# Two-layer transformer with sparse and forgetting attention and 32-expert routing

A Trainium2 kernel in Tile, and a series of changes to it. Each change is traced through the code, then its result is given.

For each of two layers the kernel runs an attention mixer and then a mixture of 32 experts over 512 tokens, with self.x held in SBUF as four token tiles of 128. The expert loop works on pairs of experts: rows are gathered by indirect DMA, up(e) and down(e) run on TensorE with weights streamed through the ring, down_out writes split rows Y, and places builds the one-hot matrices ST that scatter multiplies with Y so that add_to_x can add the product to self.x. Experts with more than 64 tokens are finished by overflow, a For_i loop whose trip count is read at run time. In the expert part the PSUM banks come from tag "up" with two slots and tag "b" with six. Semaphores and slot reuse follow from the tracked accesses of each tile, and the matmuls wrapped in pe are also kept in program order.

## The inputs

The reference program's inputs, by name, type and shape:

~~~text
x: float32 [1, 512, 1024]
c: float32 [1, 1024]
norm1_g: float32 [2, 1024]
norm2_g: float32 [2, 1024]
ada_w: float32 [2, 1024, 6144]
ada_b: float32 [2, 6144]
w_in: float32 [2, 1024, 2844]
b_forget: float32 [2, 4]
cmp_pos_k: float32 [2, 32, 64]
cmp_w1_k: float32 [2, 2048, 128]
cmp_w2_k: float32 [2, 128, 64]
cmp_pos_v: float32 [2, 32, 64]
cmp_w1_v: float32 [2, 2048, 128]
cmp_w2_v: float32 [2, 128, 64]
out_norm_g: float32 [2, 1024]
w_out: float32 [2, 1024, 1024]
router_group_w: float32 [2, 1024, 4]
router_group_b: float32 [2, 4]
router_expert_w: float32 [2, 1024, 32]
router_expert_b: float32 [2, 32]
expert_w1: float32 [2, 32, 1024, 512]
expert_w3: float32 [2, 32, 1024, 512]
expert_w2: float32 [2, 32, 512, 1024]
final_g: float32 [1024]
~~~

## The kernel

This version passes the check below. Parts that the changes do not touch are left out, as marked.

~~~python
import math
from contextlib import ExitStack
import numpy as np
import concourse.bass as bass
import concourse.tile as tile
from concourse import mybir
from concourse.bass import ds
F32 = mybir.dt.float32
F32R = mybir.dt.float32r
BF = mybir.dt.bfloat16
I32 = mybir.dt.int32
AF = mybir.ActivationFunctionType
OP = mybir.AluOpType
AX = mybir.AxisListType.X
PSUM = bass.MemoryType.PSUM
D, S, L = 1024, 512, 2
NE, DE = 32, 512
EPS = 1e-6
NEG = -1e30
NK = D // 128
NT = S // 128
THETA = 500000.0
LOG_EXP = "natural_log_exp_and_others"
C_ID, C_SEL, C_PM, C_VALID, C_ONE, C_IOTA, C_I16, C_TOK, C_PART, CF_W = 0, 128, 129, 130, 131, 132, 197, 213, 217, 218
NOWHERE = 4096.0
R_COS, R_SIN, R_CCOS, R_CSIN, R_W = 0, 512, 1024, 1088, 1152
# ... lines 27 to 29 left out
MOD = {"sh1": 0, "sc1": 1, "g1": 2, "sh2": 3, "sc2": 4, "g2": 5}
def constants():
# ... lines 32 to 36 left out
    def tables(pos):
        ang = pos.astype(np.float32)[None, :] * inv[d % 8].astype(np.float32)[:, None]
        c, s = np.cos(ang), np.sin(ang)
        c[d >= 16] = 1.0
        s[d < 8] *= -1
        s[d >= 16] = 0.0
        return c, s
    tab = np.zeros((128, R_W), np.float32)
    tab[:, R_COS:R_COS + 512], tab[:, R_SIN:R_SIN + 512] = tables(np.arange(512))
    end = np.tile(np.arange(32) * 16 + 31, 2)
# ... lines 47 to 74 left out
HELD = 2
FREED = "r0 r2 r1 r5 t0 t1 r4 r3"
PT_K = 0, 1024, 1792, 2304
PT_W = 2560
BUFS = {"L": 10, "B": 4, "v": 1, "W": 8, "P": 4, "o": 6, "us": 4}
ROT = [i ^ 8 if i < 16 else i for i in range(32)]
ORDER = (
# ... lines 82 to 84 left out
UNITS = ("sb", "nsa", "fox")
LAST = (3, 2, 1, 0)
XTP = "pj"
MIX = "tab W o P us sm ss v cp cpt ada_s PT PTs"
class K:
    def __init__(self, ctx, tc, a, taps=None, layers=(0, 1), moe=True):
# ... lines 91 to 93 left out
        self.P = ctx.enter_context(tc.tile_pool(name="persist", bufs=1))
        self.R = ctx.enter_context(tc.tile_pool(name="rows", bufs=1, space=bass.MemoryType.DRAM))
        self.free = ["ring"] * RING
        self.ring = ctx.enter_context(tc.tile_pool(name="ring", bufs=RING))
# ... lines 98 to 120 left out
    def loads(self, l):
        st = [s for s in self.steps(l) if s != ("lead", 1)]
        if ("lead", 0) in st:
            st.remove(("lead", 0))
            st.insert(4, ("v", 2))
        return st
# ... lines 127 to 170 left out
    def pump(self):
        wait = False
        for x in list(self.todo):
            key, src, shape = x
# ... lines 175 to 178 left out
            if slot is None:
                if own:
                    return
                wait = True
            elif own or not wait:
                self.todo.remove(x)
                self.free.remove(slot)
                self.load(slot, key, src, shape)
    def load(self, slot, key, src, shape):
        x = self.slot(slot, shape, "ring_" + "_".join(map(str, key)))
        load = self.nc.sync.dma_start(out=x, in_=src)
        if self.stay:
            self.tc.keep_in_program_order(load)
        self.tiles[key] = x, slot
        return load
    def early(self, behind=None):
# ... lines 195 to 203 left out
        for s in slots:
            i = next(i for i, x in enumerate(self.todo) if (x[0] == once[s] if s in once else x[0] not in once.values()))
            load = self.load(s, *self.todo.pop(i))
            if behind is not None:
                self.tc.add_manual_dep(load.ins, behind.ins.name, mybir.DependencyInfo(
                    mybir.DependencyClass.Sync, mybir.DependencyReason.DATA), reason="behind the first tokens")
        self.stay = False
    def slot(self, slot, shape, name):
        pool, n = {"ring": (self.ring, RING), "B": (self.P, BUFS["B"])}.get(slot) or ((self.T if slot[0] == "t" else self.M), 1)
        return pool.tile(shape, F32, name=name, tag=slot, bufs=n)
    def get(self, *key):
        if key not in self.tiles:
            self.pump()
        return self.tiles[key][0]
    def done(self, *key):
        slot = self.tiles.pop(key)[1]
        if slot[0] != "t":
            self.free.append(slot)
        self.pump()
    def tap(self, name, ap):
        if name in self.taps:
            self.nc.sync.dma_start(out=self.taps[name], in_=ap)
    def ev(self, out, in_):
        self.flip ^= 1
        if self.flip:
            self.nc.scalar.copy(out, in_)
        else:
            self.nc.vector.tensor_copy(out, in_)
    def split(self, hi, lo, x, he=None, le=None):
        (he or self.nc.scalar.copy)(hi, x)
        (le or self.nc.vector).tensor_sub(lo, x, hi)
    def t4(self, tag, shape, dt, name):
        return (self.P if tag == "L" else self.M).tile(shape, dt, name=name, tag=tag, bufs=BUFS[tag])
    def bank(self, name="bank"):
        if self.nb == 8:
            tag = "up" if name == "up" else "b"
        else:
            tag = "T" if name in ("T", "Sc", "hn", "lg", "cmp_p", "cmp_q", "cmp_r") else "pj"
        return self.ps.tile([128, 512], F32, name=name, tag=tag, bufs={"b": 6, "up": 2, "T": 2, "pj": 2}[tag])
    def banks2(self, name):
        return self.ps.tile([128, 2, 512], F32, name=name, tag="S", bufs=2)
    def run(self):
# ... lines 246 to 248 left out
        self.cT = P.tile([128, NK], F32, name="cT")
        nc.gpsimd.dma_start(out=self.cT, in_=a["c"])
        self.x = P.tile([128, NT, D], F32, name="x")
        self.cf = P.tile([128, CF_W], F32, name="cf")
# ... lines 253 to 256 left out
        self.sa = P.tile([128, L, A_W], F32, name="sa")
        nc.gpsimd.dma_start(out=self.sa, in_=a["sa"])
        self.consts()
        self.mods = {l: P.tile([128, 32], F32, name=f"mods{l}") for l in self.layers}
        for l in self.layers:
            self.layer = l
            with ExitStack() as c:
                self.M = c.enter_context(self.tc.tile_pool(name=f"mix{l}", bufs=1, reuse_waits="tile"))
                self.ps = c.enter_context(self.tc.tile_pool(name=f"mps{l}", bufs=1, space=PSUM, reuse_waits="tile"))
                self.nb = 4
                self.mixer()
            if self.moe_on:
                with ExitStack() as c:
                    self.M = c.enter_context(self.tc.tile_pool(name=f"moe{l}", bufs=1, reuse_waits="tile"))
                    self.ps = c.enter_context(self.tc.tile_pool(name=f"eps{l}", bufs=1, space=PSUM, reuse_waits="tile"))
# ... lines 272 to 275 left out
    def consts(self):
        nc, P, a = self.nc, self.P, self.a
        self.ones_bf = P.tile([128, 128], BF, name="ones_bf")
        nc.vector.memset(self.ones_bf, 1.0)
        self.ident = self.cf[:, C_ID:C_ID + 128]
        self.eps = P.tile([128, 1], F32, name="eps")
        nc.vector.memset(self.eps, EPS)
        e = P.tile([128, NK], F32, name="silu_e")
# ... lines 284 to 287 left out
    def late(self):
        nc, P, a = self.nc, self.P, self.a
        load = lambda out, in_: self.tc.keep_in_program_order(nc.sync.dma_start(out=out, in_=in_))
        self.cbf = P.tile([128, B_BLK], BF, name="cbf")
        self.cr = P.tile([128, CB_W - B_BLK], F32R, name="cr")
# ... lines 293 to 299 left out
    def rows(self, l, load=None):
        self.gr = self.P.tile([128, 512], F32, name="gr", tag="gr", bufs=1)
        for i in range(4):
            (load or self.nc.gpsimd.dma_start)(out=self.gr[32 * i:32 * i + 1, :], in_=self.a["adag"][l, i:i + 1, :])
    def smalls(self, l, load=None):
        load = load or self.nc.gpsimd.dma_start
        load(out=self.tab, in_=self.a["tab"])
        load(out=self.sm, in_=self.a["sm"][l])
    def ada(self, l, nm, c, how):
        nc = self.nc
        self.ada_flush()
        s = self.M.tile([128, 512], F32, name="ada_s", tag="ada_s", bufs=1)
# ... lines 312 to 342 left out
    def ada_flush(self):
        if self.pend:
            for f in self.bits:
                f()
            self.bits = []
            self.ada_sum(*self.pend)
            self.pend = None
# ... lines 350 to 370 left out
    def gate_rows(self, l, g, out):
        for c in range(2):
            i = 32 * ({"g1": 0, "g2": 2}[g] + c)
            p = self.bank("gb_p")
            self.nc.tensor.matmul(p, self.cf[i:i + 1, C_SEL:C_SEL + 1].to_broadcast([1, 128]), self.gr[i:i + 1, :], start=True, stop=True,
                                  tile_position=(i, 0))
            if g == "g1":
                self.ev(out[:, 512 * c:512 * c + 512], p)
            else:
                for b in range(2):
                    self.nc.scalar.copy(out[64 * b:64 * b + 64, b ^ c, :], p[64 * b:64 * b + 64, :])
    def rstd(self, t, junk, table=False):
        nc = self.nc
        ss = self.M.tile([128, 2], F32, name="ss", bufs=4)
        nc.scalar.activation(junk, self.x[:, t, :], AF.Square, accum_out=ss[:, 0:1])
        if table:
            self.tc.keep_in_program_order(nc.scalar.preload_act_table_set(LOG_EXP))
        nc.scalar.activation(ss[:, 1:2], ss[:, 0:1], AF.Ln, scale=1.0 / D, bias=self.eps)
        nc.scalar.activation(ss[:, 1:2], ss[:, 1:2], AF.Exp, scale=-0.5)
        return ss[:, 1:2]
    def add_to_x(self, p, t, c):
        x = self.x[:, t, 512 * c:512 * c + 512]
        self.nc.vector.tensor_add(x, x, p)
    def mixer(self):
# ... lines 395 to 399 left out
        for tag in MIX.split():
            if tag == "tab":
                self.tab = self.M.tile([128, R_W], F32, name="tab")
            elif tag == "sm":
                self.sm = self.M.tile([128, SM_W], F32, name="sm")
            else:
                n, b = {"cp": (128, 2), "cpt": (512, 1), "PTs": (PT_W, 1), "W": (512, BUFS["W"]), "P": (D, BUFS["P"]),
                        "v": (D, 1), "o": (512, BUFS["o"]), "us": (512, BUFS["us"]), "ss": (2, 4), "PT": (512, 2), "ada_s": (512, 1)}[tag]
                self.M.tile([128, n], F32, name="place", tag=tag, bufs=b)
# ... lines 409 to 435 left out
    def half(self, f):
        def go(*a):
            k = f.__name__, a
            if k not in self.halves:
                self.halves[k] = f(*a)
            next(self.halves[k], None)
        return go
    def go_on(self):
        todo, self.later = self.later, []
        for f in todo:
            f()
    def ln1(self, l):
# ... lines 448 to 451 left out
        hs = [self.P.tile([128, 2, 2, 512], F32R, name=f"h{k}", tag="B", bufs=BUFS["B"]) for k in range(NK // 2)]
# ... lines 453 to 458 left out
        def norm(pr):
            for t in (2 * pr, 2 * pr + 1):
                n1[t] = self.t4("P", [128, D], F32, "nrm")
                r = self.rstd(t, n1[t], first and t == 0)
                nc.vector.tensor_scalar_mul(n1[t], self.x[:, t, :], r)
        def turn(pr, kh):
            r = slice(256 * pr, 256 * pr + 256)
            for c in range(2):
# ... lines 467 to 472 left out
                for j, k in enumerate(ks):
                    A, B = mods[:, 8 + k:9 + k], mods[:, k:k + 1]
# ... lines 475 to 490 left out
    def us(self, shape=(128, 512), dt=F32):
        return self.M.tile(list(shape), dt, name="us", bufs=BUFS["us"])
    def split_qk(self, l, c, s, he=None, le=None):
        w = self.get("wqk", l, c)[:, s]
        parts = []
        for h in range(2):
            wh = self.t4("W", [128, 4, 128], F32R, "wh")
            wl = self.t4("W", [128, 4, 128], F32R, "wl")
            self.split(wh, wl, w[:, 4 * h:4 * h + 4, :], he=he, le=le or (self.nc.vector if l == self.layers[0] and c > 5 else self.nc.gpsimd))
            parts.append((wh, wl))
        if s:
            self.done("wqk", l, c)
        return parts
# ... lines 504 to 593 left out
    def gates(self, l):
# ... lines 595 to 603 left out
        g = M.tile([n, 512], F32, name="gT", tag="PT", bufs=2)
        nc.scalar.copy(g, p[:n, :])
        self.later.append(lambda: self.gates_end(g, n))
    def gates_end(self, g, n):
# ... lines 608 to 611 left out
        self.gp1 = M.tile([128, NT, 24], F32, name="gp1")
# ... lines 613 to 615 left out
        f, e = M.tile([4, 512], F32, name="fx", tag="PT", bufs=2), self.us((4, 512))
# ... lines 617 to 623 left out
        self.fr = self.P.tile([128, 512], F32R, name="fr", bufs=1)
# ... lines 625 to 628 left out
    def compress(self, l):
        nc, M, sm = self.nc, self.M, self.sm
        X = [self.t4("L", [128, 4, 8, 32], F32, f"X{h}") for h in range(2)]
# ... lines 632 to 648 left out
        e = M.tile([128, 128], F32, name="cmp_e", tag="cp", bufs=2)
# ... lines 650 to 655 left out
        h = M.tile([128, 128], F32, name="cmp_h", tag="cp", bufs=2)
# ... lines 657 to 666 left out
        u = M.tile([128, 64], F32, name="cmp_u")
        nc.scalar.copy(u, r[:, 0:64])
        self.cv = M.tile([128, 2, 64], F32, name="cv")
        nc.vector.tensor_copy(self.cv, r[:, 64:192].rearrange("p (g d) -> p g d", g=2))
        rot = M.tile([128, 64], F32, name="cmp_rot")
# ... lines 672 to 675 left out
        self.ck = M.tile([128, 2, 64], F32R, name="ck")
# ... lines 677 to 682 left out
    def scores(self, s, i, q, k, mask, fox=None):
        nc = self.nc
        n = 128 * (i + 1)
        for j, (x, y) in enumerate(((0, 0), (0, 1), (1, 0))):
# ... lines 687 to 689 left out
            if j == 0:
                for b in range(2):
                    nc.tensor.matmul(s[:, b, n - 128:n], self.cbf[:, B_ID:B_ID + 128], self.cbf[:, mask:mask + 128],
                                     start=False, stop=False, skip_group_check=True)
                    if fox is not None:
                        o = B_FOX - B_BLK + fox + b
                        nc.tensor.matmul(s[:, b, :n], self.cr[:, o:o + 1].to_broadcast([128, 128]), self.fr[:, :n],
                                         start=False, stop=False)
    def transposed(self, p, i, o):
        pt = self.bank("T")
        n = 128 * (i + 1)
        for kt in range(i + 1):
            self.nc.tensor.transpose(pt[:, 128 * kt:128 * kt + 128], p[:, 128 * kt:128 * kt + 128], self.ident)
        self.ev(o[:, :n], pt[:, :n])
        return o
    def softmax(self, s, i, gate=None):
        nc, M = self.nc, self.M
        n = 128 * (i + 1)
        m = M.tile([128, 4], F32, name="sm_m", bufs=4)
# ... lines 709 to 719 left out
    def units(self, us, score, out):
        pend, last = [], None
        for u in us:
            s = self.banks2("S")
            todo, self.later = self.later, []
            p = score(s, *u)
            for f in todo:
                f()
            if last is not None:
                last()
                last = None
            while len(pend) > (0 if u[0] == 3 else 1):
                assert last is None
                last = out(*pend.pop(0))
            pend.append((s, p) + u)
            yield
        while pend or last is not None:
            self.go_on()
            if last is not None:
                last()
            last = out(*pend.pop(0)) if pend else None
            yield
    def turned(self, p, i, pts):
# ... lines 743 to 752 left out
    def summed(self, pts, v, more=None):
        o = self.bank("O")
        for kt in range(NT):
            n = 128 * (NT - kt)
            for b in range(2):
                self.nc.tensor.matmul(o[64 * b:64 * b + 64, 128 * kt:512], v(kt, b), pts[:, PT_K[kt] + n * b:PT_K[kt] + n * b + n],
                                      start=kt == 0, stop=kt == NT - 1 and more is None, skip_group_check=True,
                                      tile_position=(0, 64 * b))
        if more is not None:
            more(o)
        return o
    def stream(self):
        return self.M.tile([128, PT_W], F32, name="PTs", tag="PTs", bufs=1)
    def weighted(self, s, p, i, v, pts):
        pts = [self.transposed(p[:, b, :], i, pts[b]) for b in range(2)]
        for kt in range(i + 1):
            for b in range(2):
                self.nc.tensor.matmul(s[64 * b:64 * b + 64, 0, 0:128], v(kt, b), pts[b][:, 128 * kt:128 * kt + 128],
                                      start=kt == 0, stop=kt == i, skip_group_check=True, tile_position=(0, 64 * b))
        return s[:, 0, 0:128]
    def nsa(self, l):
        nc, M = self.nc, self.M
        cmp, o, pts = {}, {}, {}
        def score(s, pr, i, j):
            if pr % 2 == 0 and j == 0:
                if i == 0:
                    cmp[0] = M.tile([128, 512], F32, name="cpt", tag="cpt", bufs=1)
                self.nsa_cmp(pr, i, cmp[0])
            self.scores(s, i, self.Q[pr // 2, pr % 2], self.Kt[3, j], B_CAU)
            g = 6 * pr + 1 + j
            return self.softmax(s, i, self.gp1[:, i, g:g + 4:3])
        def out(s, p, pr, i, j):
            v = lambda kt, b: self.V[0][:, kt, 128 * j + 64 * b:128 * j + 64 * b + 64]
            cs = cmp[0]
            def compressed(O, r):
                for b in range(2):
                    h = 32 * (2 * (pr % 2) + b)
                    nc.tensor.matmul(O[64 * b:64 * b + 64, :], self.cv[h:h + 32, b, :], cs[h:h + 32, r],
                                     start=False, stop=True, skip_group_check=True, tile_position=(h, 64 * b))
            if pr < 3:
                if i == 0:
# ... lines 794 to 798 left out
                def end():
                    if j == 0:
                        o[0] = self.o32()
                        nc.scalar.copy(o[0], self.summed(pt, v, lambda O: compressed(O, slice(0, 512))))
                    else:
                        nc.vector.tensor_add(o[0], o[0], self.summed(pt, v))
                        self.head_norm(o[0], pr)
                return end
            if i == LAST[0] and j == 0:
                o[0] = self.O[3] = self.o32()
                pts[0] = self.stream().rearrange("p (n q) -> p n q", q=512)
            r = slice(128 * i, 128 * i + 128)
            c = o[0][:, r]
            O = self.weighted(s, p, i, v, [pts[0][:, 2 * j + b] for b in range(2)])
# ... lines 813 to 819 left out
    def nsa_cmp(self, pr, i, out):
        nc, M = self.nc, self.M
        s = self.bank("Sc")
        for b in range(2):
            q = self.Q[pr // 2, b]
            for j, (x, y) in enumerate(((0, 0), (0, 1), (1, 0))):
                nc.tensor.matmul(s[:, 64 * b:64 * b + 64], q[:, x, 128 * i:128 * i + 128], self.ck[:, y, :],
                                 start=b == 0 and j == 0, stop=False, skip_group_check=True)
        nc.tensor.matmul(s[:, :128], self.cbf[:, B_ID:B_ID + 128],
                         self.cbf[:, None, B_CMP + 32 * i:B_CMP + 32 * i + 32].to_broadcast([128, 4, 32]),
                         start=False, stop=True, skip_group_check=True)
        s3 = s[:, :128].rearrange("p (h n) -> p h n", h=4)
        m = M.tile([128, 8], F32, name="cm", bufs=2)
        nc.vector.tensor_reduce(m[:, 0:4], s3, AX, OP.max)
        p = M.tile([128, 4, 32], F32, name="cp", bufs=2)
# ... lines 835 to 842 left out
        def end():
            t = self.bank("T")
            nc.tensor.transpose(t[:, :128], p.rearrange("p h n -> p (h n)"), self.ident)
            nc.vector.tensor_copy(out[:, 128 * i:128 * i + 128], t[:, :128])
# ... lines 847 to 856 left out
            def end():
                o = self.o32()
                self.nc.scalar.copy(o, self.summed(pt, lambda kt, b: v[:, kt, 128 * pr + 64 * b:128 * pr + 64 * b + 64]))
                self.head_norm(o, c + pr)
            return end
        return out
    def fox(self, l):
        def score(s, pr, i):
            self.scores(s, i, self.Q[4, pr], self.Kt[5, pr], B_CAU, fox=2 * pr)
            return self.softmax(s, i)
        return self.units([(pr, i) for pr in range(2) for i in range(NT)], score, self.pair_out(4))
# ... lines 868 to 886 left out
    def o32(self):
        return self.t4("o", [128, 512], F32, "o32")
    def head_norm(self, o, pr):
        nc, M = self.nc, self.M
        sq = M.tile([128, 512], F32, name="sq", tag="PT", bufs=2)
# ... lines 892 to 894 left out
        def end():
            p = self.bank("hn")
            for j in range(2):
                nc.tensor.matmul(p, self.cr[:, 0:128], hl[:, j, :], start=j == 0, stop=j == 1)
            nc.scalar.activation(sq, p, AF.Ln, bias=self.eps)
            nc.scalar.activation(sq, sq, AF.Exp, scale=-0.5)
            g = self.sm[:, S_ON + pr:S_ON + pr + 1]
            nc.vector.scalar_tensor_tensor(o, o, g, sq, op0=OP.mult, op1=OP.mult)
            self.tap(f"o{pr}", o)
            self.O[pr] = o
# ... lines 905 to 924 left out
    def split_o(self, k):
        oh = self.t4("L", [128, 2, 512], F32R, f"oh{k}")
        self.split(oh[:, 0, :], oh[:, 1, :], self.O[k])
        return oh
    def out_proj(self, l, ks):
        oh, parts = self.ready[ks]
        for k in ks:
            if k not in oh:
                oh[k] = self.split_o(k)
        for c in range(2):
            for t in range(NT):
                self.out_tile(t, c, oh, parts)
            yield
    def wo_parts(self, w):
        x = self.t4("W", [128, 512], F32R, "woh"), self.t4("W", [128, 512], F32R, "wol")
        self.split(*x, w, le=self.nc.gpsimd)
        return x
    def tail(self, l, n):
        if n not in self.tails:
            self.tails[n] = self.tail_steps(l, n)
        next(self.tails[n], None)
    def tail_steps(self, l, n):
# ... lines 947 to 966 left out
        for c in range(2):
            p = self.bank("po")
            nc.tensor.matmul(p, o, w[:, 512 * c:512 * c + 512], start=True, stop=True)
            self.add_to_x(p, i, c)
        if self.moe_on:
            yield
# ... lines 973 to 977 left out
    def out_tile(self, t, c, oh, parts):
        nc = self.nc
        p = self.bank("po")
        for n, k in enumerate(oh):
            for i, (x, y) in enumerate(((0, 0), (1, 0), (0, 1))):
                nc.tensor.matmul(p, oh[k][:, x, 128 * t:128 * t + 128], parts[k, c][y], start=n == 0 and i == 0,
                                 stop=n == len(oh) - 1 and i == 2)
        self.add_to_x(p, t, c)
    def router(self, l):
        nc, sm, mods = self.nc, self.sm, self.mods[l]
# ... lines 988 to 996 left out
    def moe(self):
# ... lines 998 to 1000 left out
        self.gb = self.M.tile([128, 2, 512], F32, name="gb2")
        for tag, shape in (("F", [128, 512]), ("sil", [128, 4, 64]), ("hT", [128, 4, 64])):
            self.M.tile(shape, F32, name="place", tag=tag, bufs=2)
        with self.tc.tile_pool(name=f"two{l}", bufs=1, reuse_waits="tile") as self.T:
# ... lines 1005 to 1011 left out
        with self.tc.tile_pool(name=f"rest{l}", bufs=1, reuse_waits="tile") as self.N:
# ... lines 1013 to 1031 left out
    def moe_parts(self, l, n):
        t = LAST[n]
        nx = self.nx.pop(t)
        self.nc.scalar.activation(nx, self.x[:, t, :], AF.Copy, scale=self.rs[t])
        self.nc.scalar.dma_start(out=self.rows_n[128 * t:128 * t + 128, :], in_=nx)
    def route_start(self):
        sc = lambda name, *shape: self.P.tile([128] + list(shape), F32, name=name)
        self.nx, self.rs = {}, {}
        self.rows_n = self.R.tile([S, D], F32, name=f"rows{self.layer}")
        self.lo = sc("lo", NT, 36)
        self.desc = sc("desc", 32)
        self.nc.vector.tensor_scalar(self.desc, self.cf[:, C_IOTA:C_IOTA + 32], -1.0, 32.0, op0=OP.mult, op1=OP.add)
        self.rg, self.rv, self.rk = sc("rg", NT), sc("rv", NT, 8), sc("rk", NT, 8)
        r4 = self.P.tile([128, 4, NT, 32], F32, name="r4", tag="fr", bufs=1)
        self.key, self.rank, self.wt, self.roh = r4[:, 0], r4[:, 1], r4[:, 2], r4[:, 3]
        self.sel = self.P.tile([128, NT, 32], BF, name="selb")
        self.cnt = sc("cnt", 32)
    def route_tile(self, t):
        nc = self.nc
# ... lines 1051 to 1065 left out
    def route(self):
        nc, M, sel = self.nc, self.M, self.sel
        sc = lambda name, *shape: M.tile([128] + list(shape), F32, name=name)
        p = self.bank("rank")
        for t in range(NT):
            us = [u for u in LAST if u <= t]
            for u in us:
                lhs = self.cbf[:, B_LT:B_LT + 128] if u == t else self.ones_bf
                nc.tensor.matmul(p[:, 32 * t:32 * t + 32], lhs, sel[:, u, :], start=t == 0, stop=u == us[-1],
                                 skip_group_check=True)
        for u in range(NT):
            nc.tensor.matmul(p[:, 128:160], self.ones_bf, sel[:, u, :], start=False, stop=u == NT - 1,
                             skip_group_check=True)
        nc.vector.scalar_tensor_tensor(self.rank, p[:, :128].rearrange("p (t e) -> p t e", t=NT), 1.0, sel,
                                       op0=OP.add, op1=OP.mult)
        nc.scalar.copy(self.cnt, p[:, 128:160])
        self.tap("rank", self.rank)
    def shares(self):
        nc = self.nc
        sc = lambda name, *shape: self.M.tile([128] + list(shape), F32, name=name)
        dg, d, e = sc("dg", NT, 4), sc("ld4", NT, 32), self.rv[:, :, 1:2]
        sg, r = sc("sg", NT, 1), sc("rr", NT, 1)
        keep = self.tc.keep_in_program_order
        keep(nc.vector.tensor_sub(dg, self.lo[:, :, :4], self.rg[:, :, None].to_broadcast([128, NT, 4])))
        keep(nc.vector.tensor_sub(e, e, self.rv[:, :, 0:1]))
        nc.scalar.activation(dg, dg, AF.Exp)
        nc.scalar.activation(e, e, AF.Exp)
# ... lines 1093 to 1101 left out
    def places(self):
        nc = self.nc
        q = self.bank("rankT")
        for t in range(NT):
            nc.tensor.transpose(q[0:32, 128 * t:128 * t + 128], self.rank[:, t, :], self.ident)
        self.rankT = self.N.tile([32, 512], F32R, name="rankT")
        nc.vector.tensor_copy(self.rankT, q[0:32, :])
    def chunks(self):
        nc, N, cf, cnt = self.nc, self.N, self.cf, self.cnt
        sc = lambda name, *shape: N.tile([128] + list(shape), F32, name=name)
        thr = sc("thr", 7)
        nc.vector.tensor_scalar_mul(thr, cf[:, C_IOTA + 1:C_IOTA + 8], 64.0)
        gt = N.tile([128, 32, 7], F32, name="gt", tag="us", bufs=BUFS["us"])
        nc.vector.tensor_tensor(gt, cnt[:, :, None].to_broadcast([128, 32, 7]), thr[:, None, :].to_broadcast([128, 32, 7]),
                                op=OP.is_gt)
        ex = sc("ex", 32)
        nc.vector.tensor_reduce(ex, gt, AX, OP.add)
        end = sc("end", 32)
        one = sc("one", 32)
        nc.vector.memset(one, 1.0)
        nc.vector.tensor_tensor_scan(end, one, ex, 0.0, OP.mult, OP.add)
        le = N.tile([128, 16, 32], F32, name="le", tag="us", bufs=BUFS["us"])
        i16 = cf[:, C_I16:C_I16 + 16]
        nc.vector.tensor_tensor(le, end[:, None, :].to_broadcast([128, 16, 32]), i16[:, :, None].to_broadcast([128, 16, 32]),
                                op=OP.is_le)
        ce, cs = sc("ce", 16), sc("cs", 16)
        nc.vector.tensor_reduce(ce, le, AX, OP.add)
        nc.vector.tensor_mul(le, le, ex[:, None, :].to_broadcast([128, 16, 32]))
        nc.vector.tensor_reduce(cs, le, AX, OP.add)
        nc.vector.tensor_sub(cs, i16, cs)
        self.cbase = sc("cbase", 16)
        nc.vector.tensor_scalar(self.cbase, cs, 64.0, 65.0, op0=OP.mult, op1=OP.add)
        nc.vector.tensor_scalar_min(ce, ce, 31.0)
        self.ci = N.tile([128, 17], I32, name="ci")
        nc.vector.tensor_copy(self.ci[:, 0:16], ce)
        nc.vector.tensor_copy(self.ci[:, 16:17], end[:, 31:32])
    def experts(self, l):
        nc, M = self.nc, self.M
        mods = self.mods[l][:, 16:32]
        G, XE, U, F, H, Y, ST = {}, {}, {}, {}, {}, {}, {}
        XR = [self.t4("L", [128, D], F32, f"xr{b}") for b in range(2)]
        small = self.t4("L", [128, 256], F32, "small")
        SC = small[:, 0:32]
        pieces = self.t4("L", [128, NT, 16, 8], BF, "pieces")
        index = M.tile([128, 16], I32, name="index")
# ... lines 1147 to 1150 left out
        nc.vector.tensor_copy(pieces[:, :, :, 1:2], self.cf[:, C_PART:C_PART + 1, None, None].to_broadcast([128, NT, 16, 1]))
        pe = self.tc.keep_in_program_order
        def tokens():
            wt = self.wt.rearrange("p t (e c) -> p t e c", c=2)
            rest = small[:, 128:256].rearrange("p (t e c) -> p t e c", t=NT, c=2)
            for i in range(3):
                x = pieces[:, :, :, 2 + 2 * i:4 + 2 * i]
                nc.vector.tensor_copy(x, wt if i == 0 else rest)
                if i < 2:
                    nc.vector.tensor_sub(rest, wt if i == 0 else rest, x)
        def onehot(pr):
            G[pr] = M.tile([128, NT, 2, 64], BF, name="G", tag="G", bufs=3)
            nc.vector.tensor_tensor(G[pr], self.rank[:, :, 2 * pr:2 * pr + 2, None].to_broadcast([128, NT, 2, 64]),
                                    self.cf[:, None, None, C_IOTA + 1:C_IOTA + 65].to_broadcast([128, NT, 2, 64]), op=OP.is_equal)
        def locate(pr, a=0, b=8):
            p = self.bank("wc")
            for t in LAST:
                pe(nc.tensor.matmul(p[:, a:b], G[pr][:, t].rearrange("p e s -> p (e s)"), pieces[:, t, pr, a:b],
                                    start=t == LAST[0], stop=t == LAST[-1]))
            if a == 0:
# ... lines 1171 to 1175 left out
        def gather(pr):
            return nc.gpsimd.indirect_dma_start(out=XR[pr % 2], out_offset=None, in_=self.rows_n[:, :],
                                                in_offset=bass.IndirectOffsetOnAxis(ap=index[:, pr:pr + 1], axis=0),
                                                bounds_check=S - 1, oob_is_err=False)
        def turn(pr, h):
            if h == 0:
                XE[pr] = self.t4("L", [128, NK, 128], F32, "xeT")
            p = self.bank("xg")
            for k in range(4):
                pe(nc.tensor.transpose(p[:, 128 * k:128 * k + 128], XR[pr % 2][:, 512 * h + 128 * k:512 * h + 128 * k + 128],
                                       self.ident))
            for i in range(4):
# ... lines 1188 to 1190 left out
        def up(e):
            pr, o = divmod(e, 2)
            p = U[e] = self.bank("up")
            for h in range(4):
                w = self.get("w13", l, e, h)
                for kk in range(2):
                    k = 2 * h + kk
                    for b in range(2):
                        pe(nc.tensor.matmul(p[64 * b:64 * b + 64, :], XE[pr][:, k, 64 * o:64 * o + 64], w[:, b if o else 1 - b, kk, :],
                                            start=k == 0, stop=k == 7, skip_group_check=True, tile_position=(0, 64 * b)))
                self.done("w13", l, e, h)
            if e == 0:
# ... lines 1203 to 1205 left out
            F[e] = M.tile([128, 512], F32, name="F", tag="F", bufs=2)
            nc.scalar.activation(F[e], p, AF.Copy, scale=SC[:, e:e + 1])
        def act(e):
            p = self.bank("fT")
            for f in range(4):
                pe(nc.tensor.transpose(p[:, 128 * f:128 * f + 128], F[e][:, 128 * f:128 * f + 128], self.ident))
            p3 = p.rearrange("p (f s) -> p f s", f=4)
            s = M.tile([128, 4, 64], F32, name="sil", tag="sil", bufs=2)
            a, b = (0, 64) if e % 2 else (64, 0)
            nc.scalar.activation(s, p3[:, :, a:a + 64], AF.Silu)
            H[e] = M.tile([128, 4, 64], F32, name="hT", tag="hT", bufs=2)
            nc.vector.tensor_mul(H[e], s, p3[:, :, b:b + 64])
        def down(e, then=None):
            p = self.bank("down")
            pr, o = divmod(e, 2)
            if o == 0:
                Y[pr] = [self.t4("L", [128, 2, 512], F32R, nm) for nm in ("Yh", "Yl")]
            for f in range(4):
                w = self.get("w2", l, e, f // 2)
                for b in range(2):
                    c = b ^ o
                    pe(nc.tensor.matmul(p[64 * b:64 * b + 64, :], H[e][:, f, :], w[:, f % 2, 512 * c:512 * c + 512],
                                        start=f == 0, stop=f == 3, skip_group_check=True, tile_position=(0, 64 * b)))
                if f % 2:
                    self.done("w2", l, e, f // 2)
                if f == 0 and then is not None:
                    act(then)
            return p
        def down_out(e, p):
            pr, o = divmod(e, 2)
            y = self.N.tile([128, 512], F32, name="us", bufs=BUFS["us"])
            nc.vector.tensor_mul(y, p, self.gb[:, o, :])
            for b in range(2):
                r, c = slice(64 * b, 64 * b + 64), b ^ o
                self.split(Y[pr][0][r, c, :], Y[pr][1][r, c, :], y[r, :])
        def places(pr, c):
            p = self.bank("sb")
            o = B_E32 - B_BLK + 32 * c + 2 * pr
            w = self.N.tile([32, 2, 64], F32R, name="rsel", bufs=2)
            nc.vector.tensor_copy(w, self.cr[0:32, o:o + 2, None].to_broadcast([32, 2, 64]))
            pe(nc.tensor.matmul(p, w.rearrange("p a b -> p (a b)"), self.rankT, start=True, stop=True))
            s = self.N.tile([128, 512], F32R, name="S", bufs=4)
            nc.vector.tensor_scalar(s, p, self.cf[:, C_PM:C_PM + 1], None, op0=OP.is_equal)
            ST[pr, c] = s
        def scatter(pr, tiles):
            for t in tiles:
                for c in range(2):
                    p = self.bank("sc")
                    for j in range(2):
                        pe(nc.tensor.matmul(p, ST[pr, c][:, 128 * t:128 * t + 128], Y[pr][j][:, c, :], start=j == 0, stop=j == 1))
                    self.add_to_x(p, t, c)
        self.limit = True
        for pr in range(3):
            onehot(pr)
            locate(pr, 0, 2)
            if pr < 2:
                first = gather(pr)
            if pr == 0:
                self.early(first)
        self.shares()
        tokens()
        turn(0, 0)
        turn(0, 1)
        gather(2)
        for e in range(NE):
            pr, o = divmod(e, 2)
            up(e)
            if pr < 15:
                turn(pr + 1, o)
                if o and pr < 13:
                    gather(pr + 3)
            if o == 0 and pr < 13:
                locate(pr + 3)
                if pr < 12:
                    onehot(pr + 4)
            if e > 1:
                places((e - 2) // 2, o)
            if e == 0:
                act(0)
                continue
            p = down(e - 1, e)
            if e == 1:
                yield
                self.places()
            if e == 3:
                self.chunks()
            if e > 2:
                scatter((e - 3) // 2 if o else (e - 4) // 2, (0, 1) if o else (2, 3))
            down_out(e - 1, p)
        p = down(NE - 1)
        scatter(14, (2, 3))
        down_out(NE - 1, p)
        places(15, 0)
        places(15, 1)
        self.overflow(l)
        z = self.N.tile([128, 1], F32, name="z")
        nc.scalar.copy(z, self.x[:, 0, 0:1])
        self.tc.keep_in_program_order(nc.scalar.preload_act_table_set(LOG_EXP))
        scatter(NE // 2 - 1, range(NT))
        self.limit = False
        self.tap("x2", self.x)
    def overflow(self, l):
        nc, M, a = self.nc, self.M, self.a
        mods = self.mods[l][:, 16:32]
        n = nc.values_load(self.ci[0:1, 16:17], min_val=0, max_val=15)
        with self.tc.For_i(0, n, 1) as i:
            e = nc.values_load(self.ci[0:1, ds(i, 1)], engines=[mybir.EngineType.SP, mybir.EngineType.DVE],
                               min_val=0, max_val=31)
            r = M.tile([128, NT, 2], F32, name="ov_r")
            nc.vector.tensor_scalar(r[:, :, 0:1], self.rank[:, :, ds(e, 1)], self.cbase[:, ds(i, 1)], None, op0=OP.subtract)
            nc.vector.tensor_copy(r[:, :, 1:2], self.wt[:, :, ds(e, 1)])
            G = self.t4("L", [128, NT, 2, 64], F32, "ov_G")
            rows = [self.t4("L", [128, D], F32, "ov_n") for _ in range(NT)]
            for t in range(NT):
                nc.sync.dma_start(out=rows[t], in_=self.rows_n[128 * t:128 * t + 128, :])
            for t in range(NT):
                nc.vector.tensor_tensor(G[:, t], r[:, t, 0:1, None].to_broadcast([128, 2, 64]),
                                        self.cf[:, None, C_IOTA:C_IOTA + 64].to_broadcast([128, 2, 64]), op=OP.is_equal)
            p = self.bank("wc")
            for t in range(NT):
                nc.tensor.matmul(p[64:128, 0:1], G[:, t, 0, :], r[:, t, 1:2], start=t == 0, stop=t == NT - 1,
                                 tile_position=(0, 64))
            sc = M.tile([128, 4], F32, name="wsc", bufs=2)
            nc.vector.memset(sc[0:64, 0:1], 1.0)
            nc.vector.tensor_copy(sc[64:128, 0:1], p[64:128, 0:1])
            xe = M.tile([128, NK, 64], F32, name="ov_x", tag="F", bufs=2)
            for k in range(NK):
                p = self.bank("xg")
                for t in range(NT):
                    nc.tensor.matmul(p[:, 0:64], rows[t][:, 128 * k:128 * k + 128], G[:, t, 0, :],
                                     start=t == 0, stop=t == NT - 1)
                nc.scalar.activation(xe[:, k, :], p[:, 0:64], AF.Identity, scale=mods[:, 8 + k:9 + k], bias=mods[:, k:k + 1])
            p = self.bank("up")
            for h in range(4):
                w = self.slot(f"r{h}", [128, 2, 2, 512], "ov_w")
                nc.sync.dma_start(out=w, in_=a["expert_w13"][l][ds(e, 1), h].rearrange("o p b k n -> p (o b) k n"))
                for b in range(2):
                    for kk in range(2):
                        k = 2 * h + kk
                        nc.tensor.matmul(p[64 * b:64 * b + 64, :], xe[:, k, :], w[:, b, kk, :], start=k == 0, stop=k == 7,
                                         skip_group_check=True, tile_position=(0, 64 * b))
            f = M.tile([128, 512], F32, name="F", bufs=2)
            nc.scalar.activation(f, p, AF.Copy, scale=sc[:, 0:1])
            p = self.bank("fT")
            for k in range(4):
                nc.tensor.transpose(p[:, 128 * k:128 * k + 128], f[:, 128 * k:128 * k + 128], self.ident)
            p3 = p.rearrange("p (f s) -> p f s", f=4)
            s = M.tile([128, 4, 64], F32, name="sil", bufs=2)
            nc.scalar.activation(s, p3[:, :, 0:64], AF.Silu)
            hT = M.tile([128, 4, 64], F32, name="hT", bufs=2)
            nc.vector.tensor_mul(hT, s, p3[:, :, 64:128])
            p = self.bank("down")
            for k in range(4):
                if k % 2 == 0:
                    w = self.slot(f"r{4 + k // 2}", [128, 2, D], "ov_w")
                    nc.sync.dma_start(out=w, in_=a["expert_w2"][l][ds(e, 1), k // 2].rearrange("o p k n -> p (o k) n"))
                for b in range(2):
                    nc.tensor.matmul(p[64 * b:64 * b + 64, :], hT[:, k, :], w[:, k % 2, 512 * b:512 * b + 512],
                                     start=k == 0, stop=k == 3, skip_group_check=True, tile_position=(0, 64 * b))
            y = M.tile([128, 512], F32, name="ov_y", tag="F", bufs=2)
            nc.vector.tensor_mul(y, p, self.gb[:, 0, :])
            p = self.bank("ST")
            for t in range(NT):
                nc.tensor.transpose(p[:, 128 * t:128 * t + 128], G[:, t].rearrange("p a s -> p (a s)"), self.ident)
            st = self.N.tile([128, 512], F32, name="ov_st", tag="us", bufs=BUFS["us"])
            nc.vector.tensor_copy(st, p)
            for t in range(NT):
                for c in range(2):
                    r = slice(64 * c, 64 * c + 64)
                    p = self.bank("sc")
                    nc.tensor.matmul(p, st[r, 128 * t:128 * t + 128], y[r, :], start=True, stop=True, tile_position=(64 * c, 0))
                    self.add_to_x(p, t, c)
    def final(self):
        nc = self.nc
        with self.tc.tile_pool(name="fin", bufs=1, reuse_waits="tile") as self.M:
            fg = self.M.tile([128, D], F32, name="fg")
            nc.gpsimd.dma_start(out=fg, in_=self.a["fg"])
            for t in range(NT):
                o = self.M.tile([128, D], F32, name="fo", bufs=4)
# ... lines 1385 to 1389 left out
def layout(i):
    g = {k: np.asarray(v) for k, v in i.items()}
    cf, tab, cb = constants()
    r = {"x": g["x"].reshape(S, D), "c": np.ascontiguousarray(g["c"].reshape(NK, 128).T), "cf": cf, "tab": tab, "cb": cb}
    r["expert_w2"] = np.ascontiguousarray(g["expert_w2"].reshape(L, NE, 2, 2, 128, D).transpose(0, 1, 2, 4, 3, 5))
    for n in ("cmp_w1_k", "cmp_w1_v"):
        r[n] = np.ascontiguousarray(g[n].reshape(L, 16, 128, 128).transpose(0, 2, 1, 3))
    r["ada_w"] = np.ascontiguousarray(g["ada_w"].reshape(L, 2, 4, 128, 12, 512).transpose(0, 4, 1, 3, 2, 5))
    w13 = np.stack([g["expert_w1"], g["expert_w3"]], axis=2).reshape(L, NE, 2, 4, 2, 128, DE)
    r["expert_w13"] = np.ascontiguousarray(w13.transpose(0, 1, 3, 5, 2, 4, 6))
    w = g["w_in"].reshape(L, NK, 128, -1)
# ... lines 1401 to 1415 left out
    bf[:, 0:4, 0] = g["b_forget"]
    pe = lambda v: v.reshape(L, 16, 128).transpose(0, 2, 1)
    wr = np.concatenate([g["router_group_w"], g["router_expert_w"]], axis=-1)
    ab = g["ada_b"].reshape(L, 6, 1024)
    r["sm"] = np.ascontiguousarray(np.concatenate([
        col(on),
        rep(g["router_group_b"]), rep(g["router_expert_b"]), bf,
        pe(g["cmp_pos_k"]), pe(g["cmp_pos_v"]),
        wr.reshape(L, 8, 128, 36).transpose(0, 2, 1, 3).reshape(L, 128, 288),
        g["cmp_w2_k"], g["cmp_w2_k"], g["cmp_w2_v"], wx], axis=-1))
# ... lines 1426 to 1429 left out
    r["fg"] = np.ascontiguousarray(np.broadcast_to(g["final_g"][None], (128, D)))
    assert r["sm"].shape[-1] == SM_W and r["sa"].shape[-1] == A_W
    return r
def kernel(**inputs):
    import concourse.bacc as bacc
    from concourse.bass_utils import run_bass_kernel_spmd
    nc = bacc.Bacc("TRN2", target_bir_lowering=False, num_devices=1)
    arrays, args = {}, {}
    for name, v in layout(inputs).items():
        arrays["in_" + name] = v
        args[name] = nc.dram_tensor("in_" + name, v.shape, F32, kind="ExternalInput").ap()
    args["out"] = nc.dram_tensor("out_x", (S, D), F32, kind="ExternalOutput").ap()
# ... lines 1442 to 1446 left out
~~~

## The check

Each version is built for the chip and then run in the instruction-level simulator with its race detector on. The run must end, and the outputs must be finite and agree with the reference within bounds. A version can fail by a data race (a PSUM bank conflict among them), a semaphore race, a deadlock, NaN or inf, wrong values, a read of memory that it has not written, or a refusal by the build. The simulator fills memory that was never written with NaN and refuses most reads of bytes that still belong to an earlier tile. Tile gives a tile its slot at its first write; tiles of one tag take their slots in the order in which the code first writes them, while other ready work may be reordered; a deadlock over slots is found when the kernel is built.

## Change 1, to the kernel above

~~~diff
--- before.py
+++ after.py
@@ -1247,13 +1247,17 @@
             s = self.N.tile([128, 512], F32R, name="S", bufs=4)
             nc.vector.tensor_scalar(s, p, self.cf[:, C_PM:C_PM + 1], None, op0=OP.is_equal)
             ST[pr, c] = s
-        def scatter(pr, tiles):
+        def scatter(pr, tiles, keep=False, into=None):
+            ps = {}
             for t in tiles:
                 for c in range(2):
-                    p = self.bank("sc")
+                    p = ps[t, c] = into[t, c] if into else self.bank("up" if keep else "sc")
                     for j in range(2):
-                        pe(nc.tensor.matmul(p, ST[pr, c][:, 128 * t:128 * t + 128], Y[pr][j][:, c, :], start=j == 0, stop=j == 1))
-                    self.add_to_x(p, t, c)
+                        pe(nc.tensor.matmul(p, ST[pr, c][:, 128 * t:128 * t + 128], Y[pr][j][:, c, :],
+                                            start=j == 0 and not into, stop=j == 1 and not keep, skip_group_check=True))
+                    if not keep:
+                        self.add_to_x(p, t, c)
+            return ps
         self.limit = True
         for pr in range(3):
             onehot(pr)
@@ -1280,6 +1284,9 @@
                     onehot(pr + 4)
             if e > 1:
                 places((e - 2) // 2, o)
+            if e == NE - 1:
+                places(15, 0)
+                places(15, 1)
             if e == 0:
                 act(0)
                 continue
@@ -1289,19 +1296,18 @@
                 self.places()
             if e == 3:
                 self.chunks()
-            if e > 2:
+            if 2 < e < NE - 1:
                 scatter((e - 3) // 2 if o else (e - 4) // 2, (0, 1) if o else (2, 3))
             down_out(e - 1, p)
-        p = down(NE - 1)
-        scatter(14, (2, 3))
-        down_out(NE - 1, p)
-        places(15, 0)
-        places(15, 1)
+        down_out(NE - 1, down(NE - 1))
+        scatter(14, (0, 1, 2))
+        last = scatter(14, (3,), keep=True)
         self.overflow(l)
         z = self.N.tile([128, 1], F32, name="z")
         nc.scalar.copy(z, self.x[:, 0, 0:1])
         self.tc.keep_in_program_order(nc.scalar.preload_act_table_set(LOG_EXP))
-        scatter(NE // 2 - 1, range(NT))
+        scatter(NE // 2 - 1, (0, 1, 2))
+        scatter(NE // 2 - 1, (3,), into=last)
         self.limit = False
         self.tap("x2", self.x)
     def overflow(self, l):
@@ -1335,7 +1341,7 @@
                     nc.tensor.matmul(p[:, 0:64], rows[t][:, 128 * k:128 * k + 128], G[:, t, 0, :],
                                      start=t == 0, stop=t == NT - 1)
                 nc.scalar.activation(xe[:, k, :], p[:, 0:64], AF.Identity, scale=mods[:, 8 + k:9 + k], bias=mods[:, k:k + 1])
-            p = self.bank("up")
+            p = self.bank("ov_up")
             for h in range(4):
                 w = self.slot(f"r{h}", [128, 2, 2, 512], "ov_w")
                 nc.sync.dma_start(out=w, in_=a["expert_w13"][l][ds(e, 1), h].rearrange("o p b k n -> p (o b) k n"))
~~~

This change moves places(15, ·) into the last expert step, keeps pair 14's token-tile-3 products in two "up" banks across overflow for pair 15 to accumulate onto, and renames overflow's "up" bank "ov_up". Two things are to be checked: whether the banks in last keep their sums and written-bits until the into matmuls, and whether each "S" slot reused by places(15, ·) has had its last read.

Tag "up" has two slots. Their holders before `last` are the tiles of up(30) and up(31), each emptied by `nc.scalar.activation(F[e], p, AF.Copy, scale=SC[:, e:e + 1])`. So `last = scatter(14, (3,), keep=True)` gets both, one per c, each [128, 512] F32, a full 2 KiB bank. Every bank in overflow, "ov_up" included, has tag "b" and lies in the other six banks. The Trainium skill, page "PSUM — Partial Sum Buffer", says that a starting matmul clears bits only in the bank it writes and that only TensorE changes them. The `into` matmuls, with start False, therefore add pair 15 to pair 14's sums, and add_to_x takes both once.

Tag "S" has four slots, filled in the order ST[13, 0] at e = 28, ST[13, 1] at 29, ST[14, 0] at 30, then ST[14, 1], ST[15, 0] and ST[15, 1] at 31. The last two need the slots of ST[13, 0] and ST[13, 1], last read by scatter(13, (2, 3)) at e = 30. No "S" tile follows, and pair 15's tiles live until the closing scatter, which reads them last.

Verdict: it passes the check.

Result: the version passed the check.

## Change 2, on top of change 1

~~~diff
--- before.py
+++ after.py
@@ -1341,7 +1341,7 @@
                     nc.tensor.matmul(p[:, 0:64], rows[t][:, 128 * k:128 * k + 128], G[:, t, 0, :],
                                      start=t == 0, stop=t == NT - 1)
                 nc.scalar.activation(xe[:, k, :], p[:, 0:64], AF.Identity, scale=mods[:, 8 + k:9 + k], bias=mods[:, k:k + 1])
-            p = self.bank("ov_up")
+            p = self.bank("up")
             for h in range(4):
                 w = self.slot(f"r{h}", [128, 2, 2, 512], "ov_w")
                 nc.sync.dma_start(out=w, in_=a["expert_w13"][l][ds(e, 1), h].rearrange("o p b k n -> p (o b) k n"))
~~~

This change makes overflow request its expert up-projection bank under the name "up" instead of "ov_up". Two things are to be checked: whether a slot of tag "up" can be had inside the For_i body given the tiles in last, and whether the partial sums in last stay intact until scatter with into=last reads and extends them.

Tag "up" has bufs=2. `last = scatter(14, (3,), keep=True)` reaches `self.bank("up" if keep else "sc")` with keep True for c = 0 and c = 1, so `last` holds both slots. The final accesses of these tiles stand after `self.overflow(l)`: the matmuls of `scatter(NE // 2 - 1, (3,), into=last)` and the add_to_x behind each. In the For_i body `p = self.bank("up")` is now a third tile of the tag, and the loop is built whatever its trip count n is.

The circle closes as follows. The loop needs an "up" slot. A slot is freed only when add_to_x for t = 3 has read its `last` tile. That add updates columns of self.x that the body's own add_to_x updates earlier in the code, so it waits for the loop. Three tiles contend for two slots and neither side can move. The loop also reads self.rank and self.wt, views of r4, so r4 keeps the one slot of tag "fr" and the next layer's self.fr waits too.

The partial sums are never overwritten, since no slot is granted; they are never extended either. The build deadlocks.

Verdict: it deadlocks.

Result: the version deadlocked.

~~~text
DeadlockException: Deadlock detected!
Tile fr_8056 (needed by I-8057, InstMemset from kernel.py::625) is waiting for a slot of tag 'fr' (without tag= or offset=, a tile's tag is its name) of pool 'persist' (bufs=1); all of that tag's slots are held by r4_3763.
Tile up_7265 (needed by I-7169, BassTileLoopBlock from kernel.py::1317) is waiting for a slot of tag 'up' (without tag= or offset=, a tile's tag is its name) of pool 'eps0' (bufs=2); all of that tag's slots are held by up_7149, up_7152.
If the tiles on a line above must be live at the same time, raise bufs= for their tag or give some of them another tag.
  line 1448, in kernel: with tile.TileContext(nc) as tc, ExitStack() as ctx:
~~~

## Change 3, on top of change 1

~~~diff
--- before.py
+++ after.py
@@ -1306,8 +1306,7 @@
         z = self.N.tile([128, 1], F32, name="z")
         nc.scalar.copy(z, self.x[:, 0, 0:1])
         self.tc.keep_in_program_order(nc.scalar.preload_act_table_set(LOG_EXP))
-        scatter(NE // 2 - 1, (0, 1, 2))
-        scatter(NE // 2 - 1, (3,), into=last)
+        scatter(NE // 2 - 1, range(NT))
         self.limit = False
         self.tap("x2", self.x)
     def overflow(self, l):
~~~

This change replaces the two closing scatter calls, one of which passed into=last, with a single scatter of pair 15 over range(NT). Two things are to be checked: whether the two banks in last can be released properly with no later access, and whether pair 14's contribution to token tile 3 is added to self.x exactly once.

Each of the two tiles in `last` is written by two matmuls, j = 0 and j = 1. With the `into` call gone these are its only accesses, and a tile's release depends on its accesses alone, so each "up" slot is freed after its second matmul. The body of overflow asks for "ov_up", which has tag "b". No slot is contended here.

In the expert loop `if 2 < e < NE - 1:` ends with scatter(13, (2, 3)) at e = 30, so pair 14 is scattered only after the loop. `scatter(14, (0, 1, 2))` adds three token tiles in two halves each. `scatter(14, (3,), keep=True)` computes its two banks and skips add_to_x through `if not keep:`. The new closing call has pr = 15 and into None: it takes fresh "sc" banks, starts them at j == 0 and adds pair 15 alone.

Pair 14 thus reaches token tile 3 zero times. Overflow does not make it up, because its cbase begins at 65. Tokens 384 to 511 whose rank in expert 28 or 29 is at most 64 lose that output in all 1024 columns, in both layers, and the values are wrong.

Verdict: it gives wrong values.

Result: the version gave wrong values.

~~~text
output 0 (1, 512, 1024): relative error 1.942e-01 (under 2e-2 is asked for); farthest at (0, 428, 69): 11.098578453063965 for -6.378142356872559
~~~

## Change 4, to the kernel above

~~~diff
--- before.py
+++ after.py
@@ -1335,7 +1335,7 @@
                     nc.tensor.matmul(p[:, 0:64], rows[t][:, 128 * k:128 * k + 128], G[:, t, 0, :],
                                      start=t == 0, stop=t == NT - 1)
                 nc.scalar.activation(xe[:, k, :], p[:, 0:64], AF.Identity, scale=mods[:, 8 + k:9 + k], bias=mods[:, k:k + 1])
-            p = self.bank("up")
+            p = self.bank("ov_up")
             for h in range(4):
                 w = self.slot(f"r{h}", [128, 2, 2, 512], "ov_w")
                 nc.sync.dma_start(out=w, in_=a["expert_w13"][l][ds(e, 1), h].rearrange("o p b k n -> p (o b) k n"))
~~~

This change makes overflow request its up-projection bank under the name "ov_up", which bank() maps to tag "b" rather than "up". Two things are to be checked: whether the six slots of tag "b" suffice for the banks live together in the For_i body, and whether the accumulation over h in that bank is complete and read before its slot is reused.

The For_i body takes its "b" tiles in this order: one "wc", eight "xg", one "ov_up", one "fT", one "down", one "ST" and eight "sc", 21 per trip over six slots. Each has a consumer that needs no later bank: tensor_copy into sc, the Identity activation into xe, the Copy activation into f, Silu and tensor_mul, tensor_mul into y, tensor_copy into st, and add_to_x. The last seven "b" banks taken before the loop, one "down", four "sc" and two "sb", are read out by tensor_mul, add_to_x and tensor_scalar ahead of it. A slot therefore always comes free from work earlier in the code, and no circle can form.

The new bank receives 16 matmuls: for each b eight values of k, with `start=k == 0, stop=k == 7`. The half b = 1 starts while b = 0 is open, but they write partitions 64 to 127 and 0 to 63. The Trainium skill, page "PSUM — Partial Sum Buffer", confines a start's clearing to the quadrants written, so both sums survive. `nc.scalar.activation(f, p, AF.Copy, scale=sc[:, 0:1])` reads the bank after all 16, and its slot is released only after that read.

Verdict: it passes the check.

Result: the version passed the check.
